# A change to a kernel

A Trainium2 kernel in Tile. Each change is traced through the code before it is run; then its result is given, and at the end why.

## The inputs

From the reference program:

~~~python
D_MODEL = 1024
BATCH = 1
SEQ = 256
DEPTH = 2
N_MEM = 256
N_EVEN = (DEPTH + 1) // 2
N_ODD = DEPTH // 2
EPS = 1e-6
RET_HEADS = 6
RET_DK = 64
RET_DV = 128
RET_QK = RET_HEADS * RET_DK
RET_V = RET_HEADS * RET_DV
RET_CHUNK = 128
ROPE_THETA = 10000.0
S5_WIDTH = D_MODEL // 4
S5_GROUP = 16
S5_GROUPS = S5_WIDTH // S5_GROUP
S5_STATE = 64
EVEN_IN = 2 * RET_QK + 2 * RET_V + S5_WIDTH
EVEN_MIX = RET_V + S5_WIDTH
M2_DINNER = 2 * D_MODEL
M2_HEADDIM = 64
M2_HEADS = M2_DINNER // M2_HEADDIM
M2_GROUPS = 4
M2_HPG = M2_HEADS // M2_GROUPS
M2_STATE = 128
M2_CONV = 4
M2_CHUNK = 128
M2_CONV_DIM = M2_DINNER + 2 * M2_GROUPS * M2_STATE
M2_IN = M2_DINNER + M2_CONV_DIM + M2_HEADS
XA_HEADS = 4
XA_HEAD_DIM = D_MODEL // XA_HEADS
FFN_DENSE = 2816
N_EXPERTS = 8
TOP_K = 2
FFN_EXPERT = 3584
MOE_BLOCK = 1024
F32 = jnp.float32
kernel_name = 'hybrid_retention_s5_mamba2_moe'
~~~

The reference program's inputs, by name, type and shape:

~~~text
x: float32 [1, 256, 1024]
mem: float32 [1, 256, 1024]
positions: int32 [1, 256]
mem_norm: float32 [1024]
norm_mix: float32 [2, 1024]
norm_xattn: float32 [2, 1024]
norm_ffn: float32 [2, 1024]
xa_wq: float32 [2, 1024, 1024]
xa_wk: float32 [2, 1024, 1024]
xa_wv: float32 [2, 1024, 1024]
xa_wo: float32 [2, 1024, 1024]
ev_w_in: float32 [1, 1024, 2560]
ev_s5_lam_re: float32 [1, 16, 64]
ev_s5_lam_im: float32 [1, 16, 64]
ev_s5_log_dt: float32 [1, 16]
ev_s5_b_re: float32 [1, 16, 64, 16]
ev_s5_b_im: float32 [1, 16, 64, 16]
ev_s5_c_re: float32 [1, 16, 16, 64]
ev_s5_c_im: float32 [1, 16, 16, 64]
ev_s5_d: float32 [1, 256]
ev_s5_w_glu: float32 [1, 256, 256]
ev_s5_b_glu: float32 [1, 256]
ev_w_out: float32 [1, 1024, 1024]
ev_ffn_w1: float32 [1, 1024, 2816]
ev_ffn_w3: float32 [1, 1024, 2816]
ev_ffn_w2: float32 [1, 2816, 1024]
od_w_in: float32 [1, 1024, 5152]
od_conv_w: float32 [1, 4, 3072]
od_conv_b: float32 [1, 3072]
od_dt_bias: float32 [1, 32]
od_a_log: float32 [1, 32]
od_d: float32 [1, 32]
od_norm: float32 [1, 2048]
od_w_out: float32 [1, 2048, 1024]
od_router: float32 [1, 1024, 8]
od_moe_w1: float32 [1, 8, 1024, 3584]
od_moe_w3: float32 [1, 8, 1024, 3584]
od_moe_w2: float32 [1, 8, 3584, 1024]
final_norm: float32 [1024]
~~~

## The kernel

This version passes the check below. Parts that the changes do not touch are left out, as marked.

~~~python
import math
from contextlib import ExitStack
import numpy as np
import concourse.bass as bass
import concourse.tile as tile
from concourse import mybir
from concourse.masks import make_identity
from concourse._compat import with_exitstack
F32 = mybir.dt.float32
F32R = mybir.dt.float32r
BF16 = mybir.dt.bfloat16
I32 = mybir.dt.int32
# ... lines 13 to 16 left out
P = 128
T = 256
D = 1024
# ... lines 20 to 28 left out
SE = 96
# ... lines 30 to 49 left out
CAPS = [96, 64] * 4
def _consts():
# ... lines 52 to 54 left out
    for h in range(6):
        lg = math.log1p(-(2.0 ** (-5 - h)))
        mk.append(np.where(t >= s, np.exp(np.maximum(t - s, 0) * lg) * 0.125, 0.0))
# ... lines 58 to 65 left out
    sl = np.arange(64, SE)
    slots = np.concatenate([np.arange(64), sl, sl, np.arange(64)]).astype(np.float32)
    slots = np.broadcast_to(slots[None, :], (P, NS))
# ... lines 69 to 74 left out
def body(ctx, tc, a, out):
    nc = tc.nc
    V, S, G, PE = nc.vector, nc.scalar, nc.gpsimd, nc.tensor
    uid = [0]
    def nm(s):
        uid[0] += 1
        return f"{s}_{uid[0]}"
    cst = ctx.enter_context(tc.tile_pool(name="cst", bufs=1))
    wpool = ctx.enter_context(tc.tile_pool(name="wpool", bufs=1))
# ... lines 84 to 89 left out
    slots = {"pool": None, "n": [0, 0, 0], "x": (0, 0, 0, ()), "pair": None, "w": [None] * 3}
    def wtile(i, shape, dt):
        base, ext = SLOTS[i], slots["x"][i]
        tag = ("w", "wh", "wl")[i]
# ... lines 94 to 121 left out
    def load_w(src, nk, n, parts=1):
        w = load_raw(src, nk, n)
        wh = wtile(1, [P, nk, n], F32R)
        wl = wtile(2, [P, nk, n], F32R)
        for k in range(parts):
            sl = slice(k * nk // parts, (k + 1) * nk // parts)
            mark["a"] = S.activation(wh[:, sl], w[:, sl], AF.Copy)
            mark["v"] = V.tensor_sub(wl[:, sl], w[:, sl], wh[:, sl].bitcast(F32))
        return wh, wl
    def split(dh, dl, src, scale=None):
        if scale is None:
            return S.activation(dh, src, AF.Copy), V.tensor_sub(dl, src, dh.bitcast(F32))
        return (S.activation(dh, src, AF.Copy, scale=scale),
                V.scalar_tensor_tensor(dl, src, scale, dh.bitcast(F32), ALU.mult, ALU.subtract))
# ... lines 136 to 141 left out
        PE.matmul(ps, ll, rh, start=start, stop=False)
        PE.matmul(ps, lh, rh, start=False, stop=False)
        PE.matmul(ps, lh, rl, start=False, stop=stop)
    def mm3w(ps, wh, wl, xh, xl, start, stop):
        PE.matmul(ps, wh, xl, start=start, stop=False)
        PE.matmul(ps, wh, xh, start=False, stop=False)
        PE.matmul(ps, wl, xh, start=False, stop=stop)
    pp = cst.tile([P, PPN], F32, name="pp")
    cs = cst.tile([P, CS_SLOT + NS + 3 * NE], F32, name="cs")
    h = cst.tile([P, 2, D], F32, name="h")
# ... lines 152 to 161 left out
    for c in range(2):
        sl = slice(c * 512, (c + 1) * 512)
        nc.sync.dma_start(h[:, :, sl], a["x"][0, :, sl].rearrange("(b p) n -> p b n", p=P))
# ... lines 165 to 187 left out
    def mean_square(junk, src, ms, n=D):
        S.activation(junk, src, AF.Square, scale=n ** -0.5, accum_out=ms)
    def normed(src):
        xn = act.tile([P, 2, D], F32, tag="xn", bufs=1, name=nm("xn"))
# ... lines 192 to 198 left out
    def trans_split(xn, wname, tag="xT"):
        xh = act.tile([P, 8, T], F32R, tag=tag + "h", bufs=1, name=nm("xTh"))
        xl = act.tile([P, 8, T], F32R, tag=tag + "l", bufs=1, name=nm("xTl"))
        for k2 in range(4):
# ... lines 203 to 207 left out
            for j in range(2):
                kb = 2 * k2 + j
                mark["x", kb] = split(xh[:, kb, :], xl[:, kb, :], pt[:, j, :], ppc(wname, kb))
# ... lines 211 to 213 left out
    def load_cols(wsrc):
        t = [load_w(wsrc[hf * 512:(hf + 1) * 512, :], 4, 256) for hf in range(2)]
        return lambda kb, sl: (t[kb // 4][0][:, kb % 4, sl], t[kb // 4][1][:, kb % 4, sl])
    def feat_block(ps, w, m, xh, xl):
        for kb in range(8):
            wh, wl = w(kb, slice(m * P, (m + 1) * P))
            mm3w(ps, wh, wl, xh[:, kb, :], xl[:, kb, :], kb == 0, kb == 7)
# ... lines 221 to 227 left out
    def lin_tok(xh, xl, wsrc, c0, n, evac, bank=None):
        pb = [(bank or pacc)() for _ in range(2)]
        nk = 4 if n <= 256 else 2
        for q in range(8 // nk):
            wh, wl = load_w(wsrc[q * nk * P:(q + 1) * nk * P, c0:c0 + n], nk, n)
            for k in range(nk):
                kb = q * nk + k
                for tb in range(2):
                    mm3(pb[tb][:, :n], xh[:, kb, tb * P:(tb + 1) * P], xl[:, kb, tb * P:(tb + 1) * P],
                        wh[:, k, :], wl[:, k, :], kb == 0, kb == 7)
        for tb in range(2):
            evac(tb, pb[tb][:, :n])
    class OutProj:
        def __init__(self, nkb):
            self.nkb, self.k, self.pb = nkb, 0, [[pacc() for _ in range(2)] for _ in range(2)]
        def add(self, xh, xl, wsrc):
            wh, wl = load_w(wsrc, 1, D)
            wh, wl = wh[:, 0, :], wl[:, 0, :]
            st, sp = self.k == 0, self.k == self.nkb - 1
            for c in range(2):
                for tb in range(2):
                    mm3(self.pb[tb][c], xh[:, tb * P:(tb + 1) * P], xl[:, tb * P:(tb + 1) * P],
                        wh[:, c * 512:(c + 1) * 512], wl[:, c * 512:(c + 1) * 512], st, sp)
# ... lines 251 to 259 left out
    def normed_T(wname):
        r = row_stats()
        xn = act.tile([P, 2, D], F32, tag="xn", bufs=1, name=nm("xn"))
# ... lines 263 to 265 left out
    def row_stats():
        junk = act.tile([P, 2, D], F32, tag="xn", bufs=1, name=nm("xn"))
        s4 = act.tile([P, 2, 2], F32, tag="s4", bufs=2, name=nm("s4"))
        for c in range(2):
            for tb in range(2):
                sl = slice(c * 512, (c + 1) * 512)
                mean_square(junk[:, tb, sl], h[:, tb, sl], s4[:, tb, c:c + 1])
# ... lines 273 to 278 left out
    def row_bcast(pool, r):
        pt = ptr()
# ... lines 281 to 283 left out
        S.copy(rb, pt[:, :T])
# ... lines 285 to 295 left out
        S.activation(cn, tmp, AF.Sin, bias=halfpi)
    def mem_load():
        memt = act.tile([P, 2, D], F32, tag="kTh", bufs=1, name="memt")
# ... lines 299 to 304 left out
    def k_chunks(layer, chunks, bank=None):
        if layer not in kt:
            kt[layer] = (act.tile([P, 8, T], F32R, tag="kTh", bufs=1, name=nm("kh")),
                         act.tile([P, 8, T], F32R, tag="kTl", bufs=1, name=nm("kl")))
        kh, kl = kt[layer]
        lin_feat(mem[0], mem[1], a["xa_wk"][layer], 4, lambda b, ps: split(kh[:, b, :], kl[:, b, :], ps), order=chunks,
                 bank=bank)
    def v_all(layer, pool, chunks, bank=None, vv=None):
        vh, vl = vv or (pool.tile([P, 2, D], F32R, name=nm("vh")), pool.tile([P, 2, D], F32R, name=nm("vl")))
        for c in chunks:
            def ev(tb, ps, c=c):
                sl = slice(c * 512, (c + 1) * 512)
                split(vh[:, tb, sl], vl[:, tb, sl], ps)
            lin_tok(mem[0], mem[1], a["xa_wv"][layer], c * 512, 512, ev, bank=bank)
        return vh, vl
    def xattn(layer, vv):
        st = ctx2.enter_context(tc.tile_pool(name=f"xa{layer}", bufs=1))
# ... lines 322 to 333 left out
        def stage_q(hd):
            qh = st.tile([P, 2, T], F32R, tag="qh", bufs=2, name=nm("qh"))
            ql = st.tile([P, 2, T], F32R, tag="ql", bufs=2, name=nm("ql"))
            lin_feat(xh, xl, a["xa_wq"][layer], 4,
                     lambda b, ps: split(qh[:, b % 2, :], ql[:, b % 2, :], ps), order=[hd])
# ... lines 339 to 358 left out
        def stage_t(hd):
# ... lines 360 to 366 left out
            split(pTh, pTl, pt)
            pt_[hd] = (pTh, pTl)
        def stage_o(hd):
# ... lines 370 to 378 left out
            split(oh, ol, po)
# ... lines 380 to 385 left out
        for step in "q0 q1 s0 q2 s1 q3 t0 o0 s2 t1 o1 s3 w0 t2 o2 w1 t3 o3 w2 w3".split():
            {"q": stage_q, "s": stage_s, "t": stage_t, "o": stage_o, "w": stage_w}[step[0]](int(step[1]))
        proj.finish()
    def mixer0():
        st = ctx2.enter_context(tc.tile_pool(name="l0", bufs=1))
# ... lines 391 to 399 left out
        pt = ptr().rearrange("p (m t) -> p m t", m=2)
# ... lines 401 to 403 left out
        S.copy(u, pt)
# ... lines 405 to 460 left out
        def tables(hf):
# ... lines 462 to 477 left out
            tabs.append((snt, cnt))
# ... lines 479 to 524 left out
        def s5_out(j):
            t1, t3 = s5o[j]
            if j == 0:
                yps.append(pacc())
# ... lines 529 to 531 left out
            PE.matmul(yp[r0:r0 + 32, :], cfr[:, j, :], t1, start=True, stop=False, tile_position=(0, r0))
            PE.matmul(yp[r0:r0 + 32, :], cfi[:, j, :], t3, start=False, stop=True, tile_position=(0, r0))
# ... lines 534 to 575 left out
        for src, dst in ((rq, qT), (rk, kT)):
            for c in range(3):
# ... lines 578 to 580 left out
                S.copy(dst[:, c, :], pt[:, :T])
        mask = act.tile([P, 6, T], F32, tag="xn", name="mask")
# ... lines 583 to 596 left out
        def ret_y(hd):
            ms = msd[hd]
            py = ptr().rearrange("p (b d) -> p b d", b=4)
            vs = slice(hd * P, (hd + 1) * P)
            PE.matmul(py[:, 0, :], ms[:, 0:128], v[:, 0, vs], start=True, stop=True)
            PE.matmul(py[:, 1, :], ms[:, 128:256], v[:, 0, vs], start=True, stop=False)
            PE.matmul(py[:, 1, :], ms[:, 256:384], v[:, 1, vs], start=False, stop=True)
            jk = st.tile([P, 128], F32, tag="jk", bufs=2, name=nm("jk"))
            ss = st.tile([P, 2], F32, tag="rss", bufs=2, name=nm("rss"))
            for tb in range(2):
                mean_square(jk, py[:, tb, :], ss[:, tb:tb + 1], P)
            r = rstd_of(ss)
            for tb in range(2):
                V.scalar_tensor_tensor(yr[:, tb, vs], py[:, tb, :], r[:, tb:tb + 1], sg[:, tb, vs], ALU.mult, ALU.mult)
        def ret_t(c):
# ... lines 612 to 616 left out
            split(yTh[:, 2 * c:2 * c + 2, :], yTl[:, 2 * c:2 * c + 2, :], pt)
# ... lines 618 to 649 left out
        split(geh, gel, ge)
# ... lines 651 to 659 left out
        split(yTh[:, 6:8, :], yTl[:, 6:8, :], ge)
# ... lines 661 to 664 left out
    def ffn0():
        st = ctx2.enter_context(tc.tile_pool(name="ffn0", bufs=1))
# ... lines 667 to 671 left out
        def up(c):
            sl = slice(c * 256, (c + 1) * 256)
            w1 = load_cols(a["ev_ffn_w1"][0, :, sl])
            w3 = load_cols(a["ev_ffn_w3"][0, :, sl])
            fh = st.tile([P, 2, T], F32R, tag="fh", bufs=3, name=nm("fh"))
            fl = st.tile([P, 2, T], F32R, tag="fl", bufs=3, name=nm("fl"))
            for m in range(2):
                pb = pmm().rearrange("p (m t) -> p m t", m=2)
                for i, w in enumerate((w1, w3)):
                    feat_block(pb[:, i, :], w, m, xh, xl)
                sa = st.tile([P, T], F32, tag="sa", bufs=2, name=nm("sa"))
                V.tensor_mul(sa, pb[:, 0, :], rb)
                S.activation(sa, sa, AF.Silu)
                V.tensor_mul(sa, sa, pb[:, 1, :])
                split(fh[:, m, :], fl[:, m, :], sa)
# ... lines 687 to 695 left out
    def mixer1(vpool):
        st = ctx2.enter_context(tc.tile_pool(name="l1", bufs=1))
# ... lines 698 to 705 left out
        wh, wl = load_w(win[:, 5024:5152], 8, 128)
        pd = ptr()
        feat_block(pd[:, :T], lambda kb, sl: (wh[:, kb, sl], wl[:, kb, sl]), 0, xh, xl)
        dtf = st.tile([P, T], F32, name="dtf")
        V.tensor_copy(dtf, pd[:, :T])
        pt = ptr()
# ... lines 712 to 714 left out
            return st.tile([P, 2, 32], F32, name=name)
        dt, xx, ee, zz, z2, pl = [s64(f"d{i}") for i in range(6)]
        dbias = prow[:, None, 0:32].to_broadcast([P, 2, 32])
        V.tensor_tensor(xx, pt[:, :T].rearrange("p (b c) -> p b c", b=2)[:, :, 96:128], dbias, ALU.add)
        V.scalar_tensor_tensor(ee, xx, -1.0, xx, ALU.mult, ALU.min)
        S.activation(ee, ee, AF.Exp)
        V.tensor_scalar(z2, ee, 2.0, None, ALU.add)
        V.reciprocal(z2, z2)
        V.tensor_mul(zz, ee, z2)
        V.tensor_mul(z2, zz, zz)
        V.memset(pl, 1.0 / 17.0)
        for kk in (15, 13, 11, 9, 7, 5, 3, 1):
            V.tensor_mul(pl, pl, z2)
            V.tensor_scalar(pl, pl, 1.0 / kk, None, ALU.add)
        V.tensor_mul(pl, pl, zz)
        V.tensor_scalar(xx, xx, 0.0, None, ALU.max)
        V.scalar_tensor_tensor(dt, pl, 2.0, xx, ALU.mult, ALU.add)
        na = st.tile([P, 32], F32, name="na")
        S.activation(na, prow[:, 32:64], AF.Exp)
        adt = s64("adt")
        V.scalar_tensor_tensor(adt, dt, -1.0, na[:, None, :].to_broadcast([P, 2, 32]), ALU.mult, ALU.mult)
        def conv(blk, ps, dst):
            w0 = _PP["conv_w"][0] + blk * 4
            raw = st.tile([P, T], F32, tag="raw", bufs=3, name=nm("raw"))
            S.activation(raw, ps, AF.Copy)
            cv = st.tile([P, T], F32, tag="cv", bufs=2, name=nm("cv"))
            S.activation(cv, raw, AF.Identity, bias=ppc("conv_b", blk), scale=pp[:, w0 + 3:w0 + 4])
            for k in range(2, -1, -1):
                sh = 3 - k
                V.scalar_tensor_tensor(cv[:, sh:], raw[:, :T - sh], pp[:, w0 + k:w0 + k + 1], cv[:, sh:],
                                       ALU.mult, ALU.add)
            mark["silu"] = S.activation(dst, cv, AF.Silu)
        bcT = act.tile([P, 8, T], F32, tag="xn", name="bcT")
        bT, cT = bcT[:, 0:4, :], bcT[:, 4:8, :]
        lin_feat(xh, xl, win[:, 4096:5120], 4, lambda b, ps: conv(16 + b, ps, bcT[:, b, :]))
        pa = ptr()
        for tb in range(2):
            PE.matmul(pa[:32, tb * P:(tb + 1) * P], adt[:, tb, :], tri, start=True, stop=True)
        acT = st.tile([32, T], F32, name="acT")
        V.tensor_copy(acT, pa[:32, :T])
        scr = a["scr"]
        nc.sync.dma_start(scr, acT)
        pa2 = ptr()
        PE.matmul(pa2[:, 0:64], tri, adt.rearrange("p b h -> p (b h)"), start=True, stop=True)
        PE.matmul(pa2[:, 64:96], cs[:, CS_TRI + 384:CS_TRI + 512], adt[:, 0, :], start=True, stop=True)
        acu = st.tile([P, 3, 32], F32, name="acu")
        V.tensor_copy(acu[:, 0:2, :], pa2[:, 0:64].rearrange("p (b h) -> p b h", b=2))
        V.tensor_scalar(acu[:, 2, :], pa2[:, 64:96], -1.0, None, ALU.mult)
        pend = []
        def flush():
            while pend:
                pend.pop()()
        def chan_x(g):
            xs = st.tile([P, 4, T], F32, tag="xs", bufs=1, name=nm("xs"))
            xdt = st.tile([P, 2, 512], F32, tag="xdt", bufs=1, name=nm("xdt"))
            def turn_x(b):
                pt = ptr().rearrange("p (b c) -> p b c", b=2)
                for tb in range(2):
                    for j in range(2):
                        PE.transpose(pt[:, tb, j * P:(j + 1) * P], xs[:, b - 1 + j, tb * P:(tb + 1) * P], ident)
                h0 = 8 * g + (b - 1) * 2
                for tb in range(2):
                    V.tensor_tensor(
                        xdt[:, tb, (b - 1) * P:(b + 1) * P].rearrange("p (h d) -> p h d", h=4),
                        pt[:, tb, :].rearrange("p (h d) -> p h d", h=4),
                        dt[:, tb, h0:h0 + 4, None].to_broadcast([P, 4, 64]), ALU.mult)
            def ev_x(b, ps):
                conv(4 * g + b, ps, xs[:, b, :])
                flush()
                if b % 2 == 1:
                    pend.append(lambda: turn_x(b))
            lin_feat(xh, xl, win[:, 2048 + g * 512:2560 + g * 512], 2, ev_x)
            return xs, xdt
        def chan_z(g):
            sz = st.tile([P, 4, T], F32, tag="sz", bufs=2, name=nm("sz"))
            def ev_z(b, ps):
                S.activation(sz[:, b, :], ps, AF.Silu)
                if b >= 2:
                    flush()
            lin_feat(xh, xl, win[:, g * 512:(g + 1) * 512], 2, ev_z)
            return sz
        def decay(g, q2, cb):
            acb = st.tile([P, 4, T], F32, tag="acb", bufs=1, name=nm("acb"))
            h0 = g * 8 + q2 * 4
            nc.sync.dma_start(acb, scr[h0:h0 + 4, :].partition_broadcast(P))
            L = st.tile([P, 4, 384], F32, tag="L", bufs=2, name=nm("L"))
            for k in range(4):
                hh = h0 + k
                V.tensor_scalar(L[:, k, 0:128], acb[:, k, 0:128], acu[:, 0, hh:hh + 1], 0.0, ALU.subtract, ALU.min)
                V.tensor_scalar(L[:, k, 128:256], acb[:, k, 128:256], acu[:, 2, hh:hh + 1], 0.0, ALU.subtract, ALU.min)
                V.tensor_scalar(L[:, k, 256:384], acb[:, k, 128:256], acu[:, 1, hh:hh + 1], 0.0, ALU.subtract, ALU.min)
            with after(mark["silu"]):
                S.activation(L, L, AF.Exp)
            eng = G if q2 % 2 and g < 3 else V
            eng.tensor_tensor(L, L, cb[:, None, :].to_broadcast([P, 4, 384]), ALU.mult)
            return L
        y2 = st.tile([P, T], F32, name="y2")
        G.memset(y2, 0.0)
        proj = OutProj(16)
        def decays(g):
            pc = ptr()
            PE.matmul(pc[:, 0:256], bT[:, g, 0:128], cT[:, g, :], start=True, stop=True)
            PE.matmul(pc[:, 256:384], bT[:, g, 128:256], cT[:, g, 128:256], start=True, stop=True)
            cb = st.tile([P, 384], F32, tag="cb", bufs=2, name=nm("cb"))
            V.tensor_mul(cb, pc[:, :384], cmask)
            return [decay(g, q2, cb) for q2 in range(2)]
        def heads(g, ch, sz, Ls, last=lambda: None):
            xs, xdt = ch
            yhl = {}
            def y_one(q):
                b = g * 4 + q
                py = ptr()
                for j in range(2):
                    L, k = Ls[q // 2], (2 * q + j) % 4
                    col = q * P + 64 * j
                    ro = slice(64 * j, 64 * j + 64)
                    PE.matmul(py[ro, 0:256], xdt[:, 0, col:col + 64], L[:, k, 0:256], start=True, stop=False,
                              tile_position=(0, 64 * j))
                    PE.matmul(py[ro, 128:256], xdt[:, 1, col:col + 64], L[:, k, 256:384], start=False, stop=True,
                              tile_position=(0, 64 * j))
                yy = st.tile([P, T], F32, tag="yy", bufs=2, name=nm("yy"))
                V.scalar_tensor_tensor(yy, xs[:, q, :], ppc("od_d", b), py[:, :T], ALU.mult, ALU.add)
                V.tensor_mul(yy, yy, sz[:, q, :])
                yh = st.tile([P, T], F32R, tag="yh", bufs=2, name=nm("yh"))
                yl = st.tile([P, T], F32R, tag="yl", bufs=2, name=nm("yl"))
                split(yh, yl, yy, ppc("od_norm", b))
                ysq = st.tile([P, T], F32, tag="ysq", bufs=1, name=nm("ysq"))
                G.tensor_mul(ysq, yy, yy)
                G.tensor_add(y2, y2, ysq)
                yhl[q] = (yh, yl)
            def y_out(q):
                b = g * 4 + q
                proj.add(yhl[q][0], yhl[q][1], a["od_w_out"][0, b * P:(b + 1) * P, :])
            y_one(0)
            for q in range(4):
                if q < 3:
                    y_one(q + 1)
                else:
                    last()
                y_out(q)
        z = [chan_z(0)]
        for g in range(4):
            ch = chan_x(g)
            Ls = decays(g)
            if g < 3:
                z.append(chan_z(g + 1))
            else:
                vv = v_all(1, vpool, (0,), bank=pmm)
                k_chunks(1, (2,))
                flush()
            heads(g, ch, z[g], Ls, (lambda: k_chunks(1, (3,))) if g == 3 else (lambda: None))
        ones = cs[:, CS_TRI + 128:CS_TRI + 256]
        pss = ptr()
        for tb in range(2):
            PE.matmul(pss[:, tb * P:(tb + 1) * P], y2[:, tb * P:(tb + 1) * P], ones, start=True, stop=True)
        ms = act.tile([P, 2], F32, tag="ss", bufs=2, name=nm("ms"))
        V.tensor_scalar(ms, pss[:, 0:256].rearrange("p (b c) -> p b c", b=2)[:, :, 0], 1.0 / 2048.0, None, ALU.mult)
        r = rstd_of(ms)
        proj.finish(scale=r)
        return vv
    def moe():
        st = ctx2.enter_context(tc.tile_pool(name="moe", bufs=1))
        rwp = st.tile([P, 8, 32], F32, name="rwp")
        G.memset(rwp, 0.0)
        G.tensor_copy(rwp[:, :, 0:NE], rw)
        tb16 = st.tile([P, 2, P], BF16, name="tb16")
        G.tensor_copy(tb16[:, 1, :], cs[:, CS_TRI + 128:CS_TRI + 256])
        G.tensor_sub(tb16[:, 0, :], tri, ident)
        xT = act.tile([P, 8, T], F32, tag="xTh", name="xT")
        order = []
        for k2 in range(4):
            pt = (pacc if k2 >= 2 else ptr)().rearrange("p (k t) -> p k t", k=2)
            for j in range(2):
                for tb in range(2):
                    kb = 2 * k2 + j
                    PE.transpose(pt[:, j, tb * P:(tb + 1) * P], h[:, tb, kb * P:(kb + 1) * P], ident)
            i = (V.tensor_copy if k2 == 2 else S.copy)(xT[:, 2 * k2:2 * k2 + 2, :], pt)
            order.append(i)
        pl = pmm()
        for kb in range(8):
            q = 32 * (kb % 4)
            PE.matmul(pl[q:q + 32, :T], rwp[:, kb, :], xT[:, kb, :], start=kb < 4, stop=kb >= 4, tile_position=(0, q))
        lT = st.tile([P, T], F32, name="lT")
        with after(order[3]):
            order.append(S.copy(lT, pl[:, :T]))
        hs = st.tile([P, 2, D], F32, name="hs")
        for tb in range(2):
            for c in range(2):
                G.tensor_copy(hs[:, tb, c * 512:(c + 1) * 512], h[:, tb, c * 512:(c + 1) * 512])
        pt = ptr()
        spare = pacc()
        def spares(n):
            for _ in range(n):
                PE.matmul(spare[:, 0:256], tb16[:, 0, :], tb16.rearrange("p a b -> p (a b)"), start=True, stop=True)
        spares(4)
        for tb in range(2):
            PE.matmul(pt[:, tb * NE:(tb + 1) * NE], lT[:, tb * P:(tb + 1) * P], fold, start=True, stop=True)
        lg = st.tile([P, 2, NE], F32, name="lg")
        V.tensor_copy(lg, pt[:, :2 * NE].rearrange("p (b e) -> p b e", b=2))
        spares(14)
        gt = st.tile([P, 2, NE, NE], F32, name="gt")
        eq = st.tile([P, 2, NE, NE], F32, name="eq")
        lj = lg[:, :, None, :].to_broadcast([P, 2, NE, NE])
        le = lg[:, :, :, None].to_broadcast([P, 2, NE, NE])
        lt8 = cs[:, CS_LT8:CS_LT8 + 64].rearrange("p (e j) -> p e j", e=NE)
        V.tensor_tensor(gt, lj, le, ALU.is_gt)
        V.tensor_tensor(eq, lj, le, ALU.is_equal)
        for tb in range(2):
            V.tensor_mul(eq[:, tb], eq[:, tb], lt8)
        V.tensor_add(gt, gt, eq)
        rank = st.tile([P, 2, NE], F32, name="rank")
        V.tensor_reduce(rank, gt, AX.X, ALU.add)
        selb = st.tile([P, 2, NE], BF16, name="selb")
        V.tensor_scalar(selb, rank, 2.0, None, ALU.is_lt)
        sel = st.tile([P, 2, NE], F32, name="sel")
        V.tensor_scalar(sel, rank, 2.0, None, ALU.is_lt)
        with after(order[-1]):
            r = row_stats()
        pp_ = pmm()
        PE.matmul(pp_[:, 0:8], tb16[:, 0, :], selb[:, 0, :], start=True, stop=True)
        PE.matmul(pp_[:, 8:16], tb16[:, 0, :], selb[:, 1, :], start=True, stop=False)
        PE.matmul(pp_[:, 8:16], tb16[:, 1, :], selb[:, 0, :], start=False, stop=True)
        PE.matmul(pp_[:, 16:24], tb16[:, 1, :], selb[:, 0, :], start=True, stop=False)
        PE.matmul(pp_[:, 16:24], tb16[:, 1, :], selb[:, 1, :], start=False, stop=True)
        spares(6)
        posm = st.tile([P, 2, NE], F32, name="posm")
        V.tensor_scalar(posm, sel, -10000.0, 10000.0, ALU.mult, ALU.add)
        V.tensor_tensor(posm, posm, pp_[:, 0:16].rearrange("p (b e) -> p b e", b=2), ALU.add)
        def onehot(oh, j, pos, k, eng):
            return [eng.tensor_scalar(oh[:, tb, j, :], slotrow, pos[:, tb, k:k + 1], None, ALU.is_equal)
                    for tb in range(2)]
        oh = st.tile([P, 2, 2, NS], F32, tag="oneh", bufs=2, name=nm("oneh"))
        first = onehot(oh, 0, posm, 0, V)[1]
        cnt = st.tile([P, NE], F32, name="cnt")
        V.tensor_copy(cnt[:, 1:NE], pp_[:, 17:24])
        V.tensor_scalar(cnt[:, 0:1], pp_[:, 16:17], 1000.0, None, ALU.add)
        g8 = st.tile([P, NE, NE], F32, name="g8")
        q8 = st.tile([P, NE, NE], F32, name="q8")
        cj = cnt[:, None, :].to_broadcast([P, NE, NE])
        ce = cnt[:, :, None].to_broadcast([P, NE, NE])
        V.tensor_tensor(g8, cj, ce, ALU.is_gt)
        V.tensor_tensor(q8, cj, ce, ALU.is_equal)
        V.tensor_mul(q8, q8, lt8)
        V.tensor_add(g8, g8, q8)
        rk = st.tile([P, NE], F32, name="rk")
        V.tensor_reduce(rk, g8, AX.X, ALU.add)
        perm = st.tile([P, NE, NE], F32, name="perm")
        V.tensor_tensor(perm, rk[:, None, :].to_broadcast([P, NE, NE]), place[:, :, None].to_broadcast([P, NE, NE]),
                        ALU.is_equal)
        def placed(dst, src, tmp):
# ... lines 965 to 971 left out
            oh = st.tile([P, 2, 2, NS], F32, tag="oneh", bufs=2, name=nm("oneh"))
# ... lines 973 to 975 left out
        def onehot_T(oh, j):
# ... lines 977 to 982 left out
            S.copy(ohT, pt.rearrange("p (l t) -> p l t", l=2))
# ... lines 984 to 993 left out
        def gather_kb(pt, oh, kb, src=None):
# ... lines 995 to 1000 left out
                for j in range(2):
                    gather_kb(pt[:, j, :], oh[:, :, a:b, 0:SE], 2 * k2 + j, src)
                for j in range(2):
                    kb = 2 * k2 + j
                    dst = xg[:, kb, a:b].rearrange("p e s -> p (e s)")
                    if j:
                        V.tensor_scalar(dst, pt[:, j, :], ppc("norm_ffn1", kb), None, ALU.mult)
                    else:
                        S.activation(dst, pt[:, j, :], AF.Copy, scale=ppc("norm_ffn1", kb))
        def gather(p, oh):
            xg = act.tile([P, 8, 2, SE], F32, tag="xTh" if p % 2 else "xTl", bufs=1, name=nm("xg"))
            gather_rows(xg, oh, (0, 1))
            return xg, [by_slot(oh, j, 2 * p + j) for j in range(2)], [onehot_T(oh, j) for j in range(2)]
        def halves_of(src, gs):
            yh = st.tile([P, 512], F32R, tag="yh", bufs=2, name=nm("yh"))
            yl = st.tile([P, 512], F32R, tag="yl", bufs=2, name=nm("yl"))
            split(yh, yl, src, gs)
            return yh, yl
        def spread(ohT, yh, yl, bank):
            pts = []
            for tb in range(2):
                pt = bank()
                PE.matmul(pt, ohT[:, tb * P:(tb + 1) * P], yl, start=True, stop=False)
                PE.matmul(pt, ohT[:, tb * P:(tb + 1) * P], yh, start=False, stop=True)
                pts.append(pt)
            return pts
        def add_rows(pts, c, final=False):
            sl = slice(c * 512, (c + 1) * 512)
            for tb in range(2):
                V.tensor_add(h[:, tb, sl], pts[tb], h[:, tb, sl])
                if final:
                    jk = st.tile([P, 512], F32, tag="sa", bufs=2, name=nm("jk"))
                    mean_square(jk, h[:, tb, sl], fs[:, tb, c:c + 1])
        rg = st.tile([P, 2, NE, 2], F32, name="rg")
        gate = st.tile([P, 2, NE], F32, name="gate")
        fs = act.tile([P, 2, 2], F32, tag="s4", bufs=2, name="fs")
        def gating():
            mx = st.tile([P, 4], F32, name="mx")
            for tb in range(2):
                V.tensor_reduce(mx[:, tb:tb + 1], lg[:, tb, :], AX.X, ALU.max)
                V.tensor_scalar(gate[:, tb, :], lg[:, tb, :], mx[:, tb:tb + 1], r[:, tb:tb + 1], ALU.subtract, ALU.mult)
            S.activation(gate, gate, AF.Exp)
            V.tensor_mul(gate, gate, sel)
            V.tensor_reduce(mx[:, 2:4], gate, AX.X, ALU.add)
            V.reciprocal(mx[:, 0:2], mx[:, 2:4])
            for tb in range(2):
                V.tensor_scalar(gate[:, tb, :], gate[:, tb, :], mx[:, tb:tb + 1], None, ALU.mult)
                V.tensor_copy(rg[:, tb, :, 0], r[:, tb:tb + 1].to_broadcast([P, NE]))
                placed(rg[:, tb, :, 1], gate[:, tb, :], g8 if tb else q8)
        w13, w2 = a["moe_up"], a["od_moe_w2"][0]
        onehot(oh, 1, posm, 1, G)
        with after(first):
            gating()
        idf = st.tile([P, NE], F32, name="idf")
        placed(idf, iota[:, 0:NE], q8)
        idi = st.tile([P, NE], I32, name="idi")
        V.tensor_copy(idi, idf)
        ids = [0] + [nc.values_load(idi[0:1, k:k + 1], engines=[mybir.EngineType.SP], min_val=0, max_val=NE - 1,
                                    skip_runtime_bounds_check_because="one of the experts' numbers")
                     for k in range(1, NE)]
        V.tensor_scalar(cnt[:, 0:1], cnt[:, 0:1], -1000.0, None, ALU.add)
        placed(idf, cnt, g8)
        V.tensor_sub(idf, idf, caps)
        mcf = st.tile([P, 1], F32, name="mcf")
        V.tensor_reduce(mcf, idf, AX.X, ALU.max)
        mci = st.tile([P, 1], I32, name="mci")
        V.tensor_copy(mci, mcf)
        WX = 4
        ring = ([(t, wpool, n // 2) for t, n in zip(("w", "wh", "wl"), SLOTS)] + [("wx", st, WX)]
                + [(t, act, 1) for t in ("mTl", "kTh", "mTh", "xn", "kTl")])
        ring = [(tag, pool, n) for tag, pool, n in ring for _ in range(n)]
        nxt_slot = [0]
        def raw(src):
            tag, pool, bufs = ring[nxt_slot[0] % len(ring)]
            nxt_slot[0] += 1
            w = pool.tile([P, 2, D], F32, tag=tag, bufs=bufs, name=nm("wr"))
            nc.sync.dma_start(w, src)
            return w
        NF = 7
        def w_up(e, f, k2):
            if e:
                return w13[bass.ds(ids[e], 1), f, k2].rearrange("o p k n -> p (o k) n")
            return w13[0, f, k2]
        def w_down(e, r0):
            if e:
                return w2[bass.ds(ids[e], 1), r0:r0 + 2 * P, :].rearrange("o (p k) n -> p (o k) n", k=2)
            return w2[0, r0:r0 + 2 * P, :].rearrange("(p k) n -> p k n", k=2)
        chunks = [(e, f) for e in range(NE) for f in range(NF)]
        seq = []
        for i, c in enumerate(chunks + [None]):
            up_, dn = [], []
            if c:
                up_ = [(w_up, *c, k) for k in range(4)]
            if i:
                pe, pf = chunks[i - 1]
                dn = [(w_down, pe, pf * 512 + g * 256) for g in range(2)]
            seq += up_ + dn
        loaded, used = [], [0]
        def next_w():
            k = used[0]
            used[0] += 1
            while len(loaded) < min(k + 3, len(seq)):
                loaded.append(raw(seq[len(loaded)][0](*seq[len(loaded)][1:])))
            return [loaded[k][:, i, :] for i in range(2)]
        LO, HI = slice(0, 64), slice(64, 128)
        def up_main(x, j, mid):
            m = pacc()
            ws = []
            for kb in range(8):
                if kb == 4:
                    got = mid()
                if kb % 2 == 0:
                    ws += next_w()
                for p0, o in ((0, 512), (64, 0)):
                    PE.matmul(m[p0:p0 + 64, :], x[:, kb, j, 0:64], ws[kb][:, o:o + 512], start=kb == 0, stop=kb == 7,
                              tile_position=(0, p0))
            return m, ws, got
        def up_more(x, j, ws):
            px = pacc()
            for kb in range(8):
                for q in range(4):
                    PE.matmul(px[32 * q:32 * q + 32, 0:256], x[:, kb, j, 64:SE], ws[kb][:, 256 * q:256 * q + 256],
                              start=kb == 0, stop=kb == 7, tile_position=(0, 32 * q))
            return px
        def gated(m, px, gs):
            hm = st.tile([P, 512], F32, tag="hm", bufs=2, name=nm("hm"))
            sa = st.tile([P, 512], F32, tag="sa", bufs=2, name=nm("sa"))
            S.activation(sa[LO, :], m[HI, :], AF.Silu, scale=gs[HI, 2:3])
            V.scalar_tensor_tensor(hm[LO, :], m[LO, :], gs[LO, 0:1], sa[LO, :], ALU.mult, ALU.mult)
            if px is not None:
                S.activation(sa[HI, 0:256], px[LO, 0:256], AF.Silu, scale=gs[LO, 2:3])
                V.scalar_tensor_tensor(hm[HI, 0:256], px[HI, 0:256], gs[HI, 0:1], sa[HI, 0:256], ALU.mult, ALU.mult)
            return hm
        def turn(hm, more):
            pt = ptr().rearrange("p (j s) -> p j s", j=4)
            hT = st.tile([P, 4, P], F32, tag="hT", bufs=2, name=nm("hT"))
            for j in range(4):
                n = P if j < 2 and more else 64
                PE.transpose(pt[:, j, 0:n], hm[0:n, j * P:(j + 1) * P], ident[0:n, 0:n])
            n = P if more else 64
            V.tensor_copy(hT[:, 0:2, 0:n], pt[:, 0:2, 0:n])
            S.copy(hT[:, 2:4, 0:64], pt[:, 2:4, 0:64])
            return [(hT[:, b, 0:64], hT[:, b % 2, 64 + 32 * (b // 2):96 + 32 * (b // 2)]) for b in range(4)]
        def down_main(blocks, py, first, last):
            ws = next_w() + next_w()
            for b in range(4):
                for c in range(2):
                    PE.matmul(py[c][64 * c:64 * c + 64, :], blocks[b][0], ws[b][:, 512 * c:512 * c + 512],
                              start=first and b == 0, stop=last and b == 3, tile_position=(0, 64 * c))
            return ws
        def down_more(blocks, py, ws, first, last):
            for b in (0, 2):
                for c in range(2):
                    for i in range(2):
                        p0 = 64 * (1 - c) + 32 * i
                        PE.matmul(py[c][p0:p0 + 32, :], blocks[b + i][1], ws[b + i][:, 512 * c:512 * c + 512],
                                  start=first and b == 0, stop=last and b == 2,
                                  tile_position=(0, p0))
        def finish_rows(xo, fw):
            rs = []
            for tb in range(2):
                G.tensor_mul(xo[:, tb, 0:512], h[:, tb, 0:512], fw[:, 0:512])
            for tb in range(2):
                m = st.tile([P, 1], F32, tag="rsm", bufs=2, name=nm("rsm"))
                i = V.scalar_tensor_tensor(m, fs[:, tb, 0:1], EPS, fs[:, tb, 1:2], ALU.add, ALU.add)
                rs.append(st.tile([P, 1], F32, tag="rsr", bufs=2, name=nm("rsr")))
                G.tensor_tensor(rs[tb], m, neghalf[:, :1], ALU.pow)
            for tb in range(2):
                S.activation(xo[:, tb, 0:512], xo[:, tb, 0:512], AF.Copy, scale=rs[tb])
                with after(i):
                    V.scalar_tensor_tensor(xo[:, tb, 512:D], h[:, tb, 512:D], rs[tb], fw[:, 512:D], ALU.mult, ALU.mult)
                for c in range(2):
                    sl = slice(c * 512, (c + 1) * 512)
                    nc.sync.dma_start(out[0, tb * P:(tb + 1) * P, sl], xo[:, tb, sl])
        def overflow(xo, fw):
            over = nc.values_load(mci[0:1, 0:1])
            with tc.If(over > 0):
                for rnd in range(2):
                    for e in range(NE):
                        past(e, rnd, xo, fw)
                finish_rows(xo, fw)
        def past(e, rnd, xo, fw):
            base = CAPS[e] + rnd * P
            oh2 = st.tile([P, 2, 2, NS], F32, tag="oneh", bufs=2, name=nm("oh2"))[:, :, 0, 0:P]
            for tb in range(2):
                V.tensor_scalar(oh2[:, tb, :], iota[:, 0:P], float(base), posm[:, tb, e:e + 1], ALU.add, ALU.is_equal)
            pt = ptr()
            for tb in range(2):
                PE.transpose(pt[:, tb * P:(tb + 1) * P], oh2[:, tb, :], ident)
            ohT2 = st.tile([P, 2, T], F32R, tag="ohT", bufs=4, name=nm("ohT2"))[:, 0, :]
            V.tensor_copy(ohT2, pt[:, :T])
            xg = act.tile([P, 8, P], F32, tag="xTh", bufs=1, name=nm("xgf"))
            for kb in range(8):
                pt = ptr()
                gather_kb(pt[:, :P], oh2, kb)
                V.tensor_scalar(xg[:, kb, :], pt[:, :P], ppc("norm_ffn1", kb), None, ALU.mult)
            pg = ptr()
            for tb in range(2):
                PE.matmul(pg[:, 0:2], oh2[:, tb, :], rg[:, tb, e, :], start=tb == 0, stop=tb == 1)
            gs = st.tile([P, 4], F32, tag="gs", bufs=6, name=nm("gs2"))
            V.tensor_copy(gs[:, 0:2], pg[:, 0:2])
            py = [pmm() for _ in range(2)]
            for f in range(NF):
                pa, pc = pacc(), pacc()
                for k2 in range(4):
                    wr = raw(w_up(e, f, k2))
                    for k in range(2):
                        kb = 2 * k2 + k
                        for c, pd in enumerate((pa, pc)):
                            PE.matmul(pd, xg[:, kb, :], wr[:, k, 512 * c:512 * c + 512], start=kb == 0, stop=kb == 7)
                sa = st.tile([P, 512], F32, tag="sa", bufs=2, name=nm("sa"))
                S.activation(sa, pa, AF.Silu, scale=gs[:, 0:1])
                V.scalar_tensor_tensor(sa, pc, gs[:, 0:1], sa, ALU.mult, ALU.mult)
                ptt = ptr().rearrange("p (j s) -> p j s", j=4)
                for j in range(4):
                    PE.transpose(ptt[:, j, :], sa[:, j * P:(j + 1) * P], ident)
                ht = st.tile([P, 4, P], F32, tag="hT", bufs=2, name=nm("htf"))
                V.tensor_copy(ht, ptt)
                for g in range(2):
                    wr = raw(w_down(e, f * 512 + g * 256))
                    for k in range(2):
                        for c in range(2):
                            PE.matmul(py[c], ht[:, 2 * g + k, :], wr[:, k, c * 512:(c + 1) * 512],
                                      start=f == 0 and g + k == 0, stop=f == NF - 1 and g + k == 2)
            for c in range(2):
                add_rows(spread(ohT2, *halves_of(py[c], gs[:, 1:2]), ptr), c, rnd == 1 and e == NE - 1)
        def scatter(py, gs, ohT, e):
            ys = []
            for c in range(2):
                if CAPS[e] > 64:
                    ys.append(halves_of(py[c], gs[:, 2 * c + 1:2 * c + 2]))
                else:
                    rows, rest = (HI, LO) if c else (LO, HI)
                    yh = st.tile([P, 512], F32R, tag="yh", bufs=2, name=nm("yh"))
                    yl = st.tile([P, 512], F32R, tag="yl", bufs=2, name=nm("yl"))
                    for y in (yh, yl):
                        G.memset(y[rest, :].bitcast(F32), 0.0)
                    split(yh[rows, :], yl[rows, :], py[c][rows, :], gs[rows, 2 * c + 1:2 * c + 2])
                    ys.append((yh, yl))
            def put():
                for c in range(2):
                    add_rows(spread(ohT[:, c], *ys[c], ptr), c, e == NE - 1)
            return put
        ahead, put, prev = None, None, None
        with tc.manual_schedule(engines={mybir.EngineType.PE}):
            cur = act.tile([P, 8, 2, SE], F32, tag="xTl", bufs=1, name=nm("xg")), [None, None], [None, None]
            def slots_of(j):
                cur[1][j], cur[2][j] = by_slot(oh, j, j), onehot_T(oh, j)
            gather_rows(cur[0], oh, (0,), h)
            for e, f in chunks:
                j = e % 2
                more = CAPS[e] > 64
                if f == 0:
                    if e and not j:
                        cur = ahead
                    py = [pmm() for _ in range(2)]
                    if j and e < NE - 1:
                        oh = onehots(e // 2 + 1, G)
                def mid():
                    return turn(prev[0], CAPS[prev[4]] > 64) if prev else None
                m, ws, blocks = up_main(cur[0], j, mid)
                if e + f == 0:
                    slots_of(0)
                if (e, f) == (0, NF - 1):
                    gather_rows(cur[0], oh, (1,))
                    slots_of(1)
                if put and f == 1:
                    put()
                    put = None
                if j and e < NE - 1 and f == NF - 1:
                    ahead = gather(e // 2 + 1, oh)
                wd = None
                if prev:
                    _, py_, gs_, ohT_, pe, pf = prev
                    wd = down_main(blocks, py_, pf == 0, pf == NF - 1)
                px = up_more(cur[0], j, ws) if more else None
                if wd and CAPS[pe] > 64:
                    down_more(blocks, py_, wd, pf == 0, pf == NF - 1)
                if wd and pf == NF - 1:
                    put = scatter(py_, gs_, ohT_, pe)
                prev = gated(m, px, cur[1][j]), py, cur[1][j], cur[2][j], e, f
            hm, py_, gs_, ohT_, pe, pf = prev
            blocks = turn(hm, CAPS[pe] > 64)
            wd = down_main(blocks, py_, False, True)
            if CAPS[pe] > 64:
                down_more(blocks, py_, wd, False, True)
            scatter(py_, gs_, ohT_, pe)()
        fw = pair_tiles("mTl")[0]
        nc.sync.dma_start(fw, a["rows"].partition_broadcast(P))
        xo = act.tile([P, 2, D], F32, tag="xn", name="xo")
# ... lines 1291 to 1315 left out
def arrays_of(i):
# ... lines 1317 to 1341 left out
    r["moe_up"] = np.ascontiguousarray(w13).reshape(NE, 7, 4, P, 2, D)
# ... lines 1343 to 1362 left out
def kernel(**inputs):
# ... lines 1364 to 1371 left out
    out = nc.dram_tensor("out_0_dram", (1, T, D), F32, kind="ExternalOutput").ap()
# ... lines 1373 to 1376 left out
~~~

## The check

Each version is built for the chip and then run in the instruction-level simulator with its race detector on. The run must end, and the outputs must be finite and agree with the reference within bounds. A version can fail by a data race, a semaphore race, a deadlock, NaN or inf, wrong values, a read of memory that it has not written, or a refusal by the build. The simulator fills memory that was never written with NaN and refuses most reads of bytes that still belong to an earlier tile. Tile gives a tile its slot at its first write; tiles of one tag take their slots in the order in which the code first writes them, while other ready work may be reordered; a deadlock over slots is found when the kernel is built. The race detector takes semaphore waits and drains, with what follows from them, as order. Queue order serves between TensorE's matmuls and transposes, except in the row-tile case below; on another engine it does not order a compute instruction's write after an earlier compute instruction's read, whatever the distance. It also counts as data races, when nothing orders them, two engines on one PSUM bank and 32-partition quadrant, reads included; two matmuls from different row tiles of one tiling mode into one bank and quadrant; and two Pool instructions in which different Q7 cores both read or both write the same 16 partitions, the cores being counted from each operand's start partition. A wait on an engine's compute instruction covers its earlier compute instructions. Most reads of SBUF or PSUM bytes last written under another tensor's name are refused, padding included.

## Change 1, to the kernel above

~~~diff
--- before.py
+++ after.py
@@ -874,7 +874,7 @@
         return vv
     def moe():
         st = ctx2.enter_context(tc.tile_pool(name="moe", bufs=1))
-        rwp = st.tile([P, 8, 32], F32, name="rwp")
+        rwp = st.tile([P, 512], F32, tag="hm", bufs=2, name="rwp")[:, 0:256].rearrange("p (k e) -> p k e", k=8)
         G.memset(rwp, 0.0)
         G.tensor_copy(rwp[:, :, 0:NE], rw)
         tb16 = st.tile([P, 2, P], BF16, name="tb16")
@@ -894,7 +894,7 @@
         for kb in range(8):
             q = 32 * (kb % 4)
             PE.matmul(pl[q:q + 32, :T], rwp[:, kb, :], xT[:, kb, :], start=kb < 4, stop=kb >= 4, tile_position=(0, q))
-        lT = st.tile([P, T], F32, name="lT")
+        lT = st.tile([P, 512], F32, tag="sa", bufs=2, name="lT")[:, 0:T]
         with after(order[3]):
             order.append(S.copy(lT, pl[:, :T]))
         hs = st.tile([P, 2, D], F32, name="hs")
@@ -1065,7 +1065,7 @@
         V.tensor_reduce(mcf, idf, AX.X, ALU.max)
         mci = st.tile([P, 1], I32, name="mci")
         V.tensor_copy(mci, mcf)
-        WX = 4
+        WX, WD = 1, 3
         ring = ([(t, wpool, n // 2) for t, n in zip(("w", "wh", "wl"), SLOTS)] + [("wx", st, WX)]
                 + [(t, act, 1) for t in ("mTl", "kTh", "mTh", "xn", "kTl")])
         ring = [(tag, pool, n) for tag, pool, n in ring for _ in range(n)]
@@ -1133,29 +1133,49 @@
             return hm
         def turn(hm, more):
             pt = ptr().rearrange("p (j s) -> p j s", j=4)
-            hT = st.tile([P, 4, P], F32, tag="hT", bufs=2, name=nm("hT"))
+            hh = st.tile([P, 4, P], F32R, tag="hTh", bufs=2, name=nm("hTh"))
+            hl = st.tile([P, 4, P], F32R, tag="hTl", bufs=2, name=nm("hTl"))
             for j in range(4):
                 n = P if j < 2 and more else 64
                 PE.transpose(pt[:, j, 0:n], hm[0:n, j * P:(j + 1) * P], ident[0:n, 0:n])
-            n = P if more else 64
-            V.tensor_copy(hT[:, 0:2, 0:n], pt[:, 0:2, 0:n])
-            S.copy(hT[:, 2:4, 0:64], pt[:, 2:4, 0:64])
-            return [(hT[:, b, 0:64], hT[:, b % 2, 64 + 32 * (b // 2):96 + 32 * (b // 2)]) for b in range(4)]
+            if more:
+                split(hh[:, 0:2, :], hl[:, 0:2, :], pt[:, 0:2, :])
+                split(hh[:, 2:4, 0:64], hl[:, 2:4, 0:64], pt[:, 2:4, 0:64])
+            else:
+                split(hh[:, :, 0:64], hl[:, :, 0:64], pt[:, :, 0:64])
+            return hh, hl
+        def down_w():
+            ws = []
+            for w in next_w() + next_w():
+                wh = st.tile([P, D], F32R, tag="wdh", bufs=WD, name=nm("wdh"))
+                wl = st.tile([P, D], F32R, tag="wdl", bufs=WD, name=nm("wdl"))
+                for c in range(2):
+                    sl = slice(c * 512, (c + 1) * 512)
+                    split(wh[:, sl], wl[:, sl], w[:, sl])
+                ws.append((wh, wl))
+            return ws
         def down_main(blocks, py, first, last):
-            ws = next_w() + next_w()
+            hh, hl = blocks
+            ws = down_w()
             for b in range(4):
-                for c in range(2):
-                    PE.matmul(py[c][64 * c:64 * c + 64, :], blocks[b][0], ws[b][:, 512 * c:512 * c + 512],
-                              start=first and b == 0, stop=last and b == 3, tile_position=(0, 64 * c))
+                wh, wl = ws[b]
+                for i, (x, w) in enumerate(((hl, wh), (hh, wh), (hh, wl))):
+                    for c in range(2):
+                        PE.matmul(py[c][64 * c:64 * c + 64, :], x[:, b, 0:64], w[:, 512 * c:512 * c + 512],
+                                  start=first and b + i == 0, stop=last and b == 3 and i == 2,
+                                  tile_position=(0, 64 * c))
             return ws
         def down_more(blocks, py, ws, first, last):
+            hh, hl = blocks
             for b in (0, 2):
-                for c in range(2):
-                    for i in range(2):
-                        p0 = 64 * (1 - c) + 32 * i
-                        PE.matmul(py[c][p0:p0 + 32, :], blocks[b + i][1], ws[b + i][:, 512 * c:512 * c + 512],
-                                  start=first and b == 0, stop=last and b == 2,
-                                  tile_position=(0, p0))
+                sl = slice(64 + 16 * b, 96 + 16 * b)
+                for n, (x, lo) in enumerate(((hl, 0), (hh, 0), (hh, 1))):
+                    for c in range(2):
+                        for i in range(2):
+                            p0 = 64 * (1 - c) + 32 * i
+                            PE.matmul(py[c][p0:p0 + 32, :], x[:, i, sl], ws[b + i][lo][:, 512 * c:512 * c + 512],
+                                      start=first and b + n == 0, stop=last and b == 2 and n == 2,
+                                      tile_position=(0, p0))
         def finish_rows(xo, fw):
             rs = []
             for tb in range(2):
@@ -1214,7 +1234,7 @@
                 ptt = ptr().rearrange("p (j s) -> p j s", j=4)
                 for j in range(4):
                     PE.transpose(ptt[:, j, :], sa[:, j * P:(j + 1) * P], ident)
-                ht = st.tile([P, 4, P], F32, tag="hT", bufs=2, name=nm("htf"))
+                ht = st.tile([P, 4, P], F32, tag="hTh", bufs=2, name=nm("htf"))
                 V.tensor_copy(ht, ptt)
                 for g in range(2):
                     wr = raw(w_down(e, f * 512 + g * 256))
~~~

### Trace

1. Hunks in diff order.
 - `rwp` becomes a view of the first 256 columns of a `[P, 512]` tile of tag "hm" (bufs 2), shaped `[P, 8, 32]`.
 - `lT` becomes the first 256 columns of a `[P, 512]` tile of tag "sa" (bufs 2).
 - `WX` goes from 4 to 1, and `WD = 3` is new. The weight ring loses three 8 KiB "wx" entries.
 - `turn` replaces "hT" by the split pair "hTh", "hTl" (F32R, bufs 2 each) and returns both.
 - `down_w` is new. It splits four weight slabs into tags "wdh", "wdl", `bufs=WD` each.
 - `down_main` and `down_more` issue three products per block in place of one.
 - `past` takes its `ht` from tag "hTh".

2. `rwp` on "hm". `G.memset(rwp, 0.0)` writes columns 0 to 255 under this tile's name, and `G.tensor_copy(rwp[:, :, 0:NE], rw)` follows it. Each matmul reads `rwp[:, kb, :]`, which is 32 columns inside the written 256. Columns 256 to 511 are never read through this name. The next two first writes of the tag, `hm` in `gated`, take the other slot and then this one, the latter after the eight router matmuls, which come long before. The tag closes clean. The memset and the copy start at the same partition, so each Q7 core works on its own 16 partitions.

3. `lT` on "sa". `S.copy(lT, pl[:, :T])` fills all 256 columns, and the two `fold` matmuls read 128 columns each. The next "sa" writers are in `gated`, later in code order, and wait for nothing that depends on them. This closes.

4. Space. In "moe" the removed bytes per partition are 1 KiB (`rwp`), 1 KiB (`lT`), 24 KiB (three "wx" slots of 2·1024·4 bytes) and 4 KiB ("hT"). The added bytes are 8 KiB ("hTh" and "hTl", 2·2 KiB each) and 24 KiB ("wdh" and "wdl", 3·4 KiB each). The net growth is 2 KiB. The pool totals depend on left-out lines, so the sum cannot be formed, and growth is small.

5. `turn`. With `more`, the transposes for j = 0, 1 write 128 columns of `pt` and those for j = 2, 3 write 64. `split(hh[:, 0:2, :], ...)` reads all 128 of the first two, and the second split reads `0:64` of the others. Without `more`, all four are 64 wide, and `pt[:, :, 0:64]` is what is read. No unwritten PSUM is read. ScalarE writes `dh`, then VectorE reads one PSUM input and the SBUF `dh`, which is legal. `tensor_sub` waits on `dh`, so the two engines do not read that bank together. This closes.

6. Index check in `down_more`. For b = 0, `sl` is 64:96; for b = 2, `sl` is 96:128. The old operand for block b was `hT[:, b % 2, 64 + 32 * (b // 2):...]`. For b + i this is `x[:, i, 64 + 32*(b//2):]`, the same. `start` falls on `b + n == 0`, and each `(c, i)` region sees it once, first. `stop` falls on b = 2, n = 2. In `down_main`, `start` needs `b + i == 0`, once per c; `stop` needs b = 3 and i = 2. For `down_main`, c = 0 goes to rows 0–63 and c = 1 to rows 64–127 of its own bank; `down_more` takes the other half of each bank. The quadrants are disjoint, so each `start` clears only its own bits, as the Trainium skill's PSUM page has it. The values would be right if the run got that far.

7. Slots of "wdh" and "wdl". Question: how many of these tiles are live at once? `next_w()` returns a list of two, so `next_w() + next_w()` has four entries, and `down_w` makes four pairs `ws[0]` to `ws[3]`. The tags have `bufs=WD`, 3. The fourth tile's first write, `S.activation(wh[:, 0:512], ...)`, needs one of the three slots to come free, since `ws[0]`, `ws[1]`, `ws[2]` hold them all. The slot of `ws[0]` is free when every accessor of `ws[0]` is done.

8. First trip with a previous chunk: e = 0, f = 1. `prev` comes from e = 0, f = 0, so `pe = 0` and `CAPS[0]` is 96. The TensorE work in code order is then:
 - `up_main`, with the transposes of `turn` in `mid`;
 - `down_main(blocks, py_, True, False)`: b = 0 reads `ws[0]`, b = 1 `ws[1]`, b = 2 `ws[2]`, b = 3 `ws[3]`;
 - `up_more`, because `more` holds for j = 0;
 - `down_more`, because of `if wd and CAPS[pe] > 64`: for b = 0 it reads `ws[0]` and `ws[1]`, for b = 2 `ws[2]` and `ws[3]`.

9. So the last reader of `ws[0]` is in `down_more`, through `ws[b + i][lo]` with b = 0, i = 0. The write of `ws[3]` waits for that matmul. That matmul stands on TensorE behind the b = 3 matmuls of `down_main`, which wait for the write of `ws[3]`. Could the scheduler put `down_more`'s b = 0 part ahead of b = 3? `with tc.manual_schedule(engines={mybir.EngineType.PE}):` surrounds the loop and keeps TensorE in written order. The cycle is closed: the split of `ws[3]`, then `down_main` b = 3, then `down_more` b = 0, then the release of `ws[0]`, then the split of `ws[3]`. No other slot can serve it, as `ws[1]` and `ws[2]` are also read in `down_more`.

10. Does a case exist without this? For experts with `CAPS` 64, `down_more` is skipped, and `ws[0]` is released after its b = 0 matmuls in `down_main`, so three slots suffice there. The first such expert is `pe = 1`, reached only after seven chunks of expert 0, each of which would meet the cycle.

11. Remaining places. The ring with `WX = 1` loses three entries, but `next_w` keeps only about three loads ahead of use, and the other pools remain. Raw slabs of the down weights are now released after their splits rather than after matmuls. The `ht` tile in `past` has the same 2 KiB size as "hTh", and its writer `V.tensor_copy(ht, ptt)` fills it before its matmuls. No fault shows in either.

12. Weighing. Values, operand types and index ranges hold, and space grows by only 2 KiB. The one certain fault is four live weight pairs in three slots while TensorE is held in written order. It does not depend on data, since expert 0's chunks are unrolled in Python. The forecast is that the build finds a deadlock over the "wdh" or "wdl" slots at the down projection of the first chunk.

Verdict before the run: it deadlocks (chance of passing: 3 in 100).

### Result

The version deadlocked.

~~~text
DeadlockException: Deadlock detected!
Tile wr_1145_8311 (needed by I-8312, InstDMACopy from kernel.py::1077) is waiting for a slot of tag 'mTh' of pool 'act' (bufs=1); all of that tag's slots are held by wr_1102_8007.
Tile wr_1144_8309 (needed by I-8310, InstDMACopy from kernel.py::1077) is waiting for a slot of tag 'kTh' of pool 'act' (bufs=1); all of that tag's slots are held by wr_1101_8001.
Tile wr_1159_8431 (needed by I-8432, InstDMACopy from kernel.py::1077) is waiting for a slot of tag 'kTl' of pool 'act' (bufs=1); all of that tag's slots are held by wr_1116_8123.
Tile wdh_1110_8029 (needed by I-8031, InstActivation from kernel.py::133) is waiting for a slot of tag 'wdh' of pool 'moe' (bufs=3); all of that tag's slots are held by wdh_1104_8011, wdh_1106_8017, wdh_1108_8023.
Tile wr_1137_8274 (needed by I-8275, InstDMACopy from kernel.py::1077) is waiting for a slot of tag 'wl' of pool 'wpool' (bufs=2); all of that tag's slots are held by wr_1086_7912, wr_1095_7972.
Tile wr_1142_8297 (needed by I-8298, InstDMACopy from kernel.py::1077) is waiting for a slot of tag 'wx' of pool 'moe' (bufs=1); all of that tag's slots are held by wr_1096_7978.
Tile wr_1158_8425 (needed by I-8426, InstDMACopy from kernel.py::1077) is waiting for a slot of tag 'xn' of pool 'act' (bufs=1); all of that tag's slots are held by wr_1103_8009.
Tile oneh_1551_10726 (needed by I-10727, InstTensorScalarPtr from kernel.py::944) is waiting for a slot of tag 'oneh' of pool 'moe' (bufs=2); all of that tag's slots are held by oneh_1072_7779, oneh_1230_8921.
Tile wr_1186_8611 (needed by I-8612, InstDMACopy from kernel.py::1077) is waiting for a slot of tag 'mTl' of pool 'act' (bufs=1); all of that tag's slots are held by wr_1143_8303.
Tile wr_1124_8160 (needed by I-8161, InstDMACopy from kernel.py::1077) is waiting for a slot of tag 'wh' of pool 'wpool' (bufs=3); all of that tag's slots are held by wr_1085_7906, wr_1122_8152, wr_1123_8158.
[cut]
~~~

## Trying a fix

Steps 7 to 9 found this fault. The message has wdh_1110_8029, the fourth slab's high half, first written by I-8031, waiting in pool 'moe' (bufs=3) behind wdh_1104_8011, wdh_1106_8017 and wdh_1108_8023. The repair releases the first slab before block 3, without more space.

~~~diff
--- before.py
+++ after.py
@@ -1155,5 +1155,5 @@
                 ws.append((wh, wl))
             return ws
-        def down_main(blocks, py, first, last):
+        def down_main(blocks, py, first, last, more):
             hh, hl = blocks
             ws = down_w()
@@ -1165,16 +1165,17 @@
                                   start=first and b + i == 0, stop=last and b == 3 and i == 2,
                                   tile_position=(0, 64 * c))
+                if more and b % 2:
+                    down_more(blocks, py, ws, first, last, b - 1)
             return ws
-        def down_more(blocks, py, ws, first, last):
+        def down_more(blocks, py, ws, first, last, b):
             hh, hl = blocks
-            for b in (0, 2):
-                sl = slice(64 + 16 * b, 96 + 16 * b)
-                for n, (x, lo) in enumerate(((hl, 0), (hh, 0), (hh, 1))):
-                    for c in range(2):
-                        for i in range(2):
-                            p0 = 64 * (1 - c) + 32 * i
-                            PE.matmul(py[c][p0:p0 + 32, :], x[:, i, sl], ws[b + i][lo][:, 512 * c:512 * c + 512],
-                                      start=first and b + n == 0, stop=last and b == 2 and n == 2,
-                                      tile_position=(0, p0))
+            sl = slice(64 + 16 * b, 96 + 16 * b)
+            for n, (x, lo) in enumerate(((hl, 0), (hh, 0), (hh, 1))):
+                for c in range(2):
+                    for i in range(2):
+                        p0 = 64 * (1 - c) + 32 * i
+                        PE.matmul(py[c][p0:p0 + 32, :], x[:, i, sl], ws[b + i][lo][:, 512 * c:512 * c + 512],
+                                  start=first and b + n == 0, stop=last and b == 2 and n == 2,
+                                  tile_position=(0, p0))
         def finish_rows(xo, fw):
             rs = []
@@ -1293,8 +1294,6 @@
                 if prev:
                     _, py_, gs_, ohT_, pe, pf = prev
-                    wd = down_main(blocks, py_, pf == 0, pf == NF - 1)
+                    wd = down_main(blocks, py_, pf == 0, pf == NF - 1, CAPS[pe] > 64)
                 px = up_more(cur[0], j, ws) if more else None
-                if wd and CAPS[pe] > 64:
-                    down_more(blocks, py_, wd, pf == 0, pf == NF - 1)
                 if wd and pf == NF - 1:
                     put = scatter(py_, gs_, ohT_, pe)
@@ -1302,7 +1301,5 @@
             hm, py_, gs_, ohT_, pe, pf = prev
             blocks = turn(hm, CAPS[pe] > 64)
-            wd = down_main(blocks, py_, False, True)
-            if CAPS[pe] > 64:
-                down_more(blocks, py_, wd, False, True)
+            down_main(blocks, py_, False, True, CAPS[pe] > 64)
             scatter(py_, gs_, ohT_, pe)()
         fw = pair_tiles("mTl")[0]
~~~

On TensorE the order becomes main 0, main 1, more 0, main 2, main 3, more 2. The fourth split waits only for more 0, whose operands are the first two slabs, so three slots close. The starts stay first in their own quadrants and the slot sizes do not change. What the deadlock may have hidden is the new use of F32R operands at column tile positions and the pool total; these weigh more than the order. Chance of passing: 77 in 100.

The patched version was refused by the build.

~~~text
DOES NOT COMPILE: (Matmult: I-8036)Source Kernel "kernel:"File "kernel.py",line 1164 [INTERNAL_ERROR] [NCC_IXCG864] ISA check failed
 6# 0x000055C13FB3959B in bin/walrus_driver
[cut]
~~~

### A second try, on top of the first

The first fault is gone: the build schedules, and another fault that the deadlock hid now shows. NCC_IXCG864 refuses Matmult I-8036 at line 1164, the matmul of down_main. Counted from wdh_1110_8029, the fourth slab's four split instructions are I-8031 to I-8034, so I-8035 is c = 0 and I-8036 is c = 1, an F32R matmul that starts at partition 64. Change 1 made these operands F32R but kept the column offsets. The Trainium skill's PSUM page says that float32r forces col_grp=0xf, which likely cannot serve that start. down_more starts at 32, 64 and 96 and has the same slip. The repair must keep F32R and start every output at partition 0. All 96 slots therefore go into one stationary operand, and scatter uses column 1 of gs and ohT[:, 0] for both halves.

~~~diff
--- before.py
+++ after.py
@@ -1140,5 +1140,6 @@
                 PE.transpose(pt[:, j, 0:n], hm[0:n, j * P:(j + 1) * P], ident[0:n, 0:n])
             if more:
-                split(hh[:, 0:2, :], hl[:, 0:2, :], pt[:, 0:2, :])
+                split(hh[:, 0:2, 0:SE], hl[:, 0:2, 0:SE], pt[:, 0:2, 0:SE])
+                split(hh[:, 2:4, 64:SE], hl[:, 2:4, 64:SE], pt[:, 0:2, SE:P])
                 split(hh[:, 2:4, 0:64], hl[:, 2:4, 0:64], pt[:, 2:4, 0:64])
             else:
@@ -1157,4 +1158,5 @@
         def down_main(blocks, py, first, last, more):
             hh, hl = blocks
+            ns = SE if more else 64
             ws = down_w()
             for b in range(4):
@@ -1162,20 +1164,7 @@
                 for i, (x, w) in enumerate(((hl, wh), (hh, wh), (hh, wl))):
                     for c in range(2):
-                        PE.matmul(py[c][64 * c:64 * c + 64, :], x[:, b, 0:64], w[:, 512 * c:512 * c + 512],
-                                  start=first and b + i == 0, stop=last and b == 3 and i == 2,
-                                  tile_position=(0, 64 * c))
-                if more and b % 2:
-                    down_more(blocks, py, ws, first, last, b - 1)
+                        PE.matmul(py[c][0:ns, :], x[:, b, 0:ns], w[:, 512 * c:512 * c + 512],
+                                  start=first and b + i == 0, stop=last and b == 3 and i == 2)
             return ws
-        def down_more(blocks, py, ws, first, last, b):
-            hh, hl = blocks
-            sl = slice(64 + 16 * b, 96 + 16 * b)
-            for n, (x, lo) in enumerate(((hl, 0), (hh, 0), (hh, 1))):
-                for c in range(2):
-                    for i in range(2):
-                        p0 = 64 * (1 - c) + 32 * i
-                        PE.matmul(py[c][p0:p0 + 32, :], x[:, i, sl], ws[b + i][lo][:, 512 * c:512 * c + 512],
-                                  start=first and b + n == 0, stop=last and b == 2 and n == 2,
-                                  tile_position=(0, p0))
         def finish_rows(xo, fw):
             rs = []
@@ -1249,17 +1238,14 @@
             ys = []
             for c in range(2):
-                if CAPS[e] > 64:
-                    ys.append(halves_of(py[c], gs[:, 2 * c + 1:2 * c + 2]))
-                else:
-                    rows, rest = (HI, LO) if c else (LO, HI)
-                    yh = st.tile([P, 512], F32R, tag="yh", bufs=2, name=nm("yh"))
-                    yl = st.tile([P, 512], F32R, tag="yl", bufs=2, name=nm("yl"))
-                    for y in (yh, yl):
-                        G.memset(y[rest, :].bitcast(F32), 0.0)
-                    split(yh[rows, :], yl[rows, :], py[c][rows, :], gs[rows, 2 * c + 1:2 * c + 2])
-                    ys.append((yh, yl))
+                rows = slice(0, CAPS[e])
+                yh = st.tile([P, 512], F32R, tag="yh", bufs=2, name=nm("yh"))
+                yl = st.tile([P, 512], F32R, tag="yl", bufs=2, name=nm("yl"))
+                for y in (yh, yl):
+                    G.memset(y[HI, :].bitcast(F32), 0.0)
+                split(yh[rows, :], yl[rows, :], py[c][rows, :], gs[rows, 1:2])
+                ys.append((yh, yl))
             def put():
                 for c in range(2):
-                    add_rows(spread(ohT[:, c], *ys[c], ptr), c, e == NE - 1)
+                    add_rows(spread(ohT[:, 0], *ys[c], ptr), c, e == NE - 1)
             return put
         ahead, put, prev = None, None, None
~~~

Every F32R output in the down projection now starts at partition 0, as I-8035 did when it got past the check. Each weight pair is read only in its own block, so three slots still close. Rows 0 to 95 carry the slots in order, and the memset zeroes the rest before the spread. The risks are the 64-row and 96-row F32R outputs and the layout behind ohT[:, 0] and gs, whose makers are partly left out. Space is unchanged. Chance of passing: 76 in 100.

The patched version passed the check.

The run confirms the second patch as a whole; it was not run on a chip. No run tested the row layout alone, and it leans on partly left-out makers of `ohT` and `gs`. That I-8035 got past the check is inferred from numbering. Both faults are cured and F32R is kept. Given up are the down projection's column tiles and its separate pass over the extra slots. The loop no longer reads `ohT[:, 1]`, which could be trimmed.

## Why change 1 failed

Two rules decide the case.

The first is in the check: a tile takes its slot at its first write, in code order. Where TensorE, held in written order, reads a set of tiles of one tag all in one pass and again in a second, the tag must hold them all. That `tc.manual_schedule` holds that order is inferred from its name and the deadlock. Before the change the two down functions also reread `ws`, but those were four slices of two raw slabs of the ring, and no tag had to hold four tiles for them.

The second rule is borne out by the refusal and the pass: an F32R matmul may not be given an output that starts at a column offset. As the Trainium skill's PSUM page has it, float32r forces the full column group; that this is why the ISA check refused is inferred. The refused matmul starts at partition 64; that starts at 32 and 96 are refused too was not run alone, since the last patch removed all of them together with `tile_position`. F32 operands protected these lines before, and F32 matmuls at column offsets pass in `up_main` and `up_more` still.

On a chip. The build stops while the instructions are being ordered, so no program exists and nothing reaches a chip.

The trace in hindsight. The forecast of a deadlock was right, and steps 7 to 9 decided it. Behind it stood a second fault that the trace missed. Step 6 says that the values would be right if the run got that far, and step 12 that operand types hold; the build refused an F32R matmul at a column offset once the slots closed.

Step 11 is loose in "about three loads ahead of use": `min(k + 3, len(seq))` loads indices up to k + 2, so the slab asked for plus two ahead.

Step 5 closes too narrowly: the wait on `dh` orders one split, but with `more` another split's activation reads the same bank; Tile's same-bank serialisation, not that wait, covers it.

Step 9 takes the meaning of `manual_schedule` on trust; the deadlock agrees with it. Step 10's claim for `CAPS` 64 was not run alone, but the patched version reads each pair in one block for all experts and passes with three slots.

To carry over. When a change copies operands into a new rotating tag, count the tiles still to be read by a later pass before the last tile's first write; if a fixed-order engine reads all of them in one pass and again in a second, the slots must hold them all. When it also changes the operands' dtype to F32R, check where each matmul's output starts.
